# A change to a kernel

A Trainium2 kernel in Tile. Each change is traced through the code before it is run; then its result is given, and at the end why.

## The inputs

From the reference program:

~~~python
D_MODEL = 1024
BATCH = 1
SEQ = 1024
DEPTH = 1
CHUNK = 64
N_META = 16
EPS = 1e-6
POOL_GROUPS = 4
POOL_WINDOWS = (2, 4, 8, 16)
POOL_WIDTH = D_MODEL // 4
POOL_GDIM = POOL_WIDTH // POOL_GROUPS
CONV_WIDTH = D_MODEL // 4
CONV_KSIZE = 31
FOX_HEADS = 8
FOX_HEAD_DIM = 64
FOX_WIDTH = FOX_HEADS * FOX_HEAD_DIM
Q_BLOCK = 128
N_BRANCH = 3
IN_SPLITS = (POOL_WIDTH, CONV_WIDTH, CONV_WIDTH, FOX_WIDTH, FOX_WIDTH, FOX_WIDTH, FOX_HEADS, N_BRANCH * D_MODEL)
N_IN = sum(IN_SPLITS)
N_GROUPS = 4
EXPERTS_PER_GROUP = 4
N_EXPERTS = N_GROUPS * EXPERTS_PER_GROUP
TOP_K = 2
EXPERT_HIDDEN = D_MODEL // 4
MAX_STREAM_OFFSET = 4096
D_RNN = D_MODEL
LRU_BLOCK_W = 256
LRU_BLOCKS = D_RNN // LRU_BLOCK_W
CONV_W = 4
LRU_C = 8.0
MLA_HEADS = 16
V_HEAD = D_MODEL // MLA_HEADS
QK_NOPE = 64
QK_ROPE = 32
QK_HEAD = QK_NOPE + QK_ROPE
Q_LORA = 768
KV_LORA = 256
ROPE_THETA = 10000.0
N_BRANCH_2 = 2
IN_SPLITS_2 = (D_RNN, D_RNN, Q_LORA, KV_LORA, QK_ROPE, N_BRANCH_2 * D_MODEL)
def setup_inputs(seed=0):
    out = dict(first_inputs(seed))
    for name, value in second_inputs(seed + 1).items():
        if name != "x":
            out[name + "_2"] = value
    return out
def setup_inputs(seed=0):
    import zlib
    import numpy as np
    out = dict(_drawn_inputs(seed))
    spreads = {}
    factors = {'router_g_b': 3.791,
     'router_e_b': 6.258,
     'lru_ba_2': 54.642,
     'lru_bx_2': 33.655,
     'q_a_g_2': 4.033,
     'kv_a_g_2': 3.708,
     'q_norm_g_2': 4.871,
     'k_norm_g_2': 4.809,
     'router_group_b_2': 17.303,
     'router_expert_b_2': 13.926}
    for name, (base, spread) in spreads.items():
        noise = np.random.default_rng([zlib.crc32(name.encode()), seed]).standard_normal(out[name].shape)
        drawn = base * np.exp(spread * noise) if base else spread * noise
        out[name] = __import__('jax').numpy.asarray(drawn.astype(out[name].dtype))
    for name, factor in factors.items():
        out[name] = (out[name] * factor).astype(out[name].dtype)
    return out
~~~

## The kernel

This version passes the check below. Parts that the changes do not touch are left out, as marked.

~~~python
from contextlib import ExitStack
import numpy as np
import concourse.bass as bass
import concourse.tile as tile
from concourse import mybir
from concourse._compat import with_exitstack
F32 = mybir.dt.float32
F32R = mybir.dt.float32r
BF = mybir.dt.bfloat16
I32 = mybir.dt.int32
AF = mybir.ActivationFunctionType
OP = mybir.AluOpType
# ... lines 13 to 16 left out
D = 1024
# ... lines 18 to 21 left out
EPS = 1e-6
MLS, MLD, MLR = 3, 8, 18
class Side:
# ... lines 25 to 27 left out
    def add(self, tag, gen, after=-1):
        self.q.append((tag, gen, after))
    def step(self):
        tag, gen, _ = self.q[0]
        try:
            v = next(gen)
# ... lines 34 to 37 left out
        except StopIteration:
            self.q.pop(0)
# ... lines 40 to 80 left out
class Kern:
    def __init__(self, ctx, tc, A, out, dbg=None):
        self.ctx, self.tc, self.A, self.out, self.dbg_out = ctx, tc, A, out, dbg or {}
        nc = self.nc = tc.nc
        self.te, self.ve, self.ac, self.gp, self.sy = nc.tensor, nc.vector, nc.scalar, nc.gpsimd, nc.sync
        ent = ctx.enter_context
        self.cst = ent(tc.tile_pool(name="cst", bufs=1))
        self.slab = ent(tc.tile_pool(name="slab", bufs=1))
# ... lines 89 to 93 left out
        self.LD, self.LS = 3, 1
# ... lines 95 to 97 left out
        return self.slab.tile([128, SLOT], dt, name="s4", tag="s4", bufs=41)
    def h(self, dt=F32):
        return self.slab.tile([128, 512], dt, name="s2", tag="s2", bufs=8)
# ... lines 101 to 105 left out
    def s(self, n, dt=F32, tag="sm", bufs=12):
        return self.slab.tile([128, n], dt, name=f"{tag}{n}", tag=f"{tag}{n}", bufs=bufs)
# ... lines 108 to 114 left out
    def w_emit(self, i):
        loads, n, pool = self.wq[i]
        st = self.t()
        for dst, src in loads:
            if callable(src):
                src(dst(st))
            else:
                self.sy.dma_start(dst(st), src)
        self.wstage[i] = st
    def w_split(self, i):
        loads, n, pool = self.wq[i]
        st = self.wstage.pop(i)
        hi, lo = self.t(F32R), self.t(F32R)
        self.ac.activation(hi[:, :n], st[:, :n], AF.Copy)
# ... lines 129 to 133 left out
    def w_ahead(self):
        while self.wdma < min(len(self.wq), self.wi + self.LD + 1):
            self.w_emit(self.wdma)
            self.wdma += 1
        while self.wspl < min(self.wdma, self.wi + self.LS + 1):
            self.w_split(self.wspl)
            self.wspl += 1
    def w(self):
        self.w_ahead()
        r = self.wready.pop(self.wi)
        self.wi += 1
        return r
    def split(self, src, hi, lo):
        self.ac.activation(hi, src, AF.Copy)
# ... lines 148 to 151 left out
        ve, gp, A = self.ve, self.gp, self.A
# ... lines 153 to 175 left out
        gp.iota(self.io, pattern=[[1, 192]], base=0, channel_multiplier=0, allow_small_or_imprecise_dtypes=True)
        self.pcol = self.c([128, 1])
        gp.iota(self.pcol, pattern=[[1, 1]], base=0, channel_multiplier=1, allow_small_or_imprecise_dtypes=True)
        self.tid = self.c([128, 16])
        gp.iota(self.tid, pattern=[[0, 2], [1, 8]], base=0, channel_multiplier=0,
                allow_small_or_imprecise_dtypes=True)
# ... lines 182 to 206 left out
    def rstd_a(self, ss, n, width, rows=128):
        v, q = self.s(width)[:rows], self.s(width)[:rows]
        self.ve.tensor_scalar(v, ss, 1.0 / n, EPS, op0=OP.mult, op1=OP.add)
        self.ac.activation(q, v, AF.Sqrt)
        return v, q
    def rstd_b(self, v, q):
        ve = self.ve
        r = self.s(q.shape[-1])[:q.shape[0]]
        ve.reciprocal(r, q)
# ... lines 216 to 220 left out
    def rstd(self, ss, n, width, rows=128):
        return self.rstd_b(*self.rstd_a(ss, n, width, rows))
    def sumsq(self, x, ss, n=D):
        j = self.t()
        self.ac.activation(j[:x.shape[0], :n], x, AF.Square, accum_out=ss)
    def to_T(self, xs, half, g):
        for k in range(8):
# ... lines 228 to 231 left out
            self.ac.activation(self.uh[k][:, sl], ps, AF.Copy, scale=g[:, k:k + 1])
# ... lines 233 to 260 left out
    def attn_max(self, H, half):
# ... lines 262 to 264 left out
        for ii in range(4):
# ... lines 266 to 272 left out
            for j, (c0, c1, s0) in enumerate(ch):
# ... lines 274 to 280 left out
                self.ve.tensor_reduce(mx[:, ii, j:j + 1], ps[:, c0 - s0:c1 - s0], axis=AX.X, op=OP.max)
# ... lines 282 to 284 left out
        self.ve.tensor_reduce(m, mx, axis=AX.X, op=OP.max)
# ... lines 286 to 289 left out
        self.ac.activation(m8, ps[:4, :128], AF.Copy, scale=-1.0)
# ... lines 291 to 293 left out
    def attn_stream(self, units, side, lag=2):
        pend, later = [], []
        def pv(it):
            H, U, half, j, rows, c, pf, first, last = it
            if first:
                U["pv"] = self.p()
            o = U["pv"]
            self.mm(o[:66, c:], H["v"](j)[:rows], pf[:rows, c:], first, last and not c)
            if last:
# ... lines 303 to 305 left out
                f = H["done"](half, U.pop("pv"))
                if f:
                    later.append([8, f])
        for u, (tag, geth, half) in enumerate(units):
            side.unit = u
            side.ensure(tag)
            H = geth()
# ... lines 313 to 315 left out
            U = {}
            for n, j in enumerate(order):
# ... lines 318 to 337 left out
                while len(pend) > lag:
                    pv(pend.pop(0))
                for x in later:
                    x[0] -= 1
                while later and later[0][0] <= 0:
                    later.pop(0)[1]()
        while pend:
            pv(pend.pop(0))
        for x in later:
            x[1]()
    def attn_evac(self, y, hh, half, pv, rl):
        self.ac.activation(y[hh * 64:hh * 64 + 64, half * 512:half * 512 + 512], pv[:64, :], AF.Copy)
        r = 32 * (2 * hh + half)
        self.ac.activation(rl[r:r + 1, :], pv[64:65, :], AF.Copy)
# ... lines 352 to 357 left out
    def plan_one(self):
        A = self.A
# ... lines 360 to 394 left out
    def u_one(self):
        A = self.A
        self.uh = [self.t(F32R) for _ in range(8)]
        self.ul = [self.t(F32R) for _ in range(8)]
# ... lines 399 to 401 left out
        for half in range(2):
            xs = []
            ss = self.s(4)
            for i in range(4):
                xt = self.t()
                r0 = (half * 4 + i) * 128
                self.sy.dma_start(xt[:, :D], x[r0:r0 + 128, :])
                xs.append(xt)
                self.sumsq(xt[:, :D], ss[:, i:i + 1])
            r = self.rstd(ss, D, 4)
# ... lines 412 to 415 left out
        self.sy.dma_start(mt[:NM, :D], A["meta"])
        ss = self.s(4)
        self.sumsq(mt[:NM, :D], ss[:NM, 0:1])
        r = self.rstd(ss[:NM, 0:1], D, 1, NM)
# ... lines 420 to 423 left out
        for k in range(8):
            pk = ps[:, k * NM:(k + 1) * NM]
            self.ac.activation(self.uh[k][:, 0:NM], pk, AF.Copy, scale=g[:, k:k + 1])
            self.ve.scalar_tensor_tensor(self.ul[k][:, 0:NM], pk, g[:, k:k + 1], self.uh[k][:, 0:NM],
                                         op0=OP.mult, op1=OP.subtract)
    def v_one(self):
        A, ve, ac = self.A, self.ve, self.ac
        V = self.V = [self.t() for _ in range(5)]
# ... lines 432 to 434 left out
        for grp in range(2):
            W = [self.w() for _ in range(2)]
            nc_, a = (264, 8) if grp == 0 else (256, 0)
            for b in range(9):
# ... lines 439 to 451 left out
                ac.activation(hv[:, :, 0:64], pv, AF.Copy)
# ... lines 453 to 458 left out
    def forget(self, fg):
        ve, ac = self.ve, self.ac
# ... lines 461 to 465 left out
        ve.tensor_tensor(w, w, x, op=OP.min)
        ac.activation(w, w, AF.Exp)
        self.log1p(w, u, l, z)
        ve.tensor_scalar(z, x, 0.0, None, op0=OP.min)
# ... lines 470 to 472 left out
        for b in range(9):
# ... lines 474 to 477 left out
            ac.activation(fr[:8, c0:c0 + rows], ps[:8, :rows], AF.Copy, scale=-1.0)
        F = self.t()
        on = self.t()
        ve.memset(on[:8, :1040], 1.0)
        ve.tensor_tensor_scan(F[:8, :1040], on[:8, :1040], fr[:8, :1040], 0.0, op0=OP.mult, op1=OP.add)
        Fh, Fl = self.t(F32R), self.t(F32R)
        self.split(F[:8, :1040], Fh[:8, :1040], Fl[:8, :1040])
# ... lines 485 to 487 left out
    def log1p(self, w, u, l, z):
        ve = self.ve
        ve.tensor_scalar(u, w, 1.0, None, op0=OP.add)
        self.ac.activation(l, u, AF.Ln)
        ve.tensor_scalar(u, u, -1.0, None, op0=OP.add)
        ve.tensor_scalar(z, u, 0.0, None, op0=OP.is_equal)
        ve.tensor_add(u, u, z)
        ve.reciprocal(u, u)
# ... lines 496 to 499 left out
    def kq_one(self):
        ac = self.ac
        r = []
        for meta in (True, False):
# ... lines 504 to 506 left out
            for ps, n in ((pm, NM), (pa, 512), (pb, 512)):
                if ps is not None:
                    ac.activation(t[:, c0:c0 + n], ps[:, :n], AF.Copy)
# ... lines 510 to 512 left out
    def sets(self, r0, r1):
        st = [self.t(F32R) for _ in range(4)]
# ... lines 515 to 517 left out
    def sums(self):
        self.MX = [[self.slab.tile([128, 4, 3], F32, name="mx", tag="mx", bufs=4) for _ in range(2)]
                   for _ in range(2)]
# ... lines 521 to 526 left out
    def prep_one(self, KQ, SE, h, half, Hs):
        ac, ve = self.ac, self.ve
        k, q = KQ[h // 2]
        rs = slice((h % 2) * 64, (h % 2) * 64 + 64)
        if half == 0:
            qA, qB, kA, kB = SE[h % 2]
            H = Hs[h] = dict(n=h, qA=qA, qS=qB, kA=kA, kS=kB, KM=66, KF=67, sh=NM, mQ=self.mQ1, mT=self.mT1,
# ... lines 534 to 539 left out
        H = Hs[h]
        if half and h % 2:
            KQ.pop(h // 2)
        a, b = ((0, 528), (528, 1040))[half]
        ac.activation(H["kA"][0:64, a:b], k[rs, a:b], AF.Copy)
# ... lines 545 to 548 left out
        ac.activation(H["qA"][0:64, a:b], q[rs, a:b], AF.Copy, scale=0.125)
# ... lines 550 to 552 left out
        ac.activation(H["qS"][64:128, a:b], q[rs, a:b], AF.Copy, scale=0.125)
        yield 400
    def make_ys(self):
        self.ys = {}
        z = self.t()
        self.ve.memset(z, 0.0)
        for lay in self.lays:
            ys = self.ys[lay.E] = self.d([lay.RB + lay.MS * 128, D], F32, f"ys{lay.E}")
            for b in range(lay.MS):
                if b % 3 == 0:
                    yield
                self.sy.dma_start(ys[lay.RB + b * 128:lay.RB + (b + 1) * 128, :], z[:, :D])
    def attn_one(self):
        self.ycs = self.d([4, 128, T], F32, "ycs")
        Hs, Y = {}, {}
        def done(half, pv, h):
# ... lines 569 to 573 left out
            if hh and half:
                Y.pop(pr)
                rr = self.h()
                self.ve.reciprocal(rr, rl)
# ... lines 578 to 585 left out
        for pr in range(4):
            if pr == 2:
                self.LD, self.LS = 1, 0
                SE[0] = self.sets(64, 67)
                for half in range(2):
                    for _ in prep(0, half):
                        pass
            if pr == 3:
                for half in range(2):
                    for _ in self.attn_max(Hs[0], half):
                        pass
# ... lines 597 to 600 left out
    def attn_units(self, heads, prep, Hs, done):
        side = Side(0.5)
        def mx(h, half):
            yield from self.attn_max(Hs[h], half)
        units = []
        for n, h in enumerate(heads):
            def geth(h=h, end=n == len(heads) - 1):
                H = Hs[h]
                if end:
                    self.LD, self.LS = 3, 1
# ... lines 611 to 623 left out
    def conv_pool_in(self):
        A, ac, ve = self.A, self.ac, self.ve
        cw = self.cw = self.c([128, 2, 31])
        for c in range(2):
            self.gp.dma_start(cw[:, c, :], A["conv_w"][0][:, c * 128:(c + 1) * 128].rearrange("k p -> p k"))
        self.cgl, self.cpl = [], []
        for c in range(2):
# ... lines 631 to 634 left out
            for ps, c0, n in ((vm, 14, NM), (va, 30, 512), (vb, 542, 512)):
                ac.activation(tv[:, c0:c0 + n], ps[:, :n], AF.Copy)
# ... lines 637 to 649 left out
        for c in range(2):
            pa, pb, pm = self.projT(self.w(), True)
            a = self.t()
            for ps, c0, n in ((pm, 0, NM), (pa, NM, 512), (pb, NM + 512, 512)):
                ac.activation(a[:, c0:c0 + n], ps[:, :n], AF.Copy)
            self.cpl.append(a)
    def conv_one(self):
        A, ac, ve, cw = self.A, self.ac, self.ve, self.cw
        cb, lg, lb = (self.col(A[n][0], 2) for n in ("conv_b", "conv_ln_g", "conv_ln_b"))
        y = []
        for c in range(2):
            gl, a = self.cgl[c], self.t()
            ve.tensor_scalar(a[:, :T], gl[:, 0:T], cw[:, c, 0:1], cb[:, c:c + 1], op0=OP.mult, op1=OP.add)
            yield 700
            for k in range(1, 31):
                ve.scalar_tensor_tensor(a[:, :T], gl[:, k:k + T], cw[:, c, k:k + 1], a[:, :T],
# ... lines 666 to 669 left out
        for half in range(2):
# ... lines 671 to 683 left out
            ve.tensor_scalar(v, ps, EPS, None, op0=OP.add)
            ac.activation(r, v, AF.Sqrt)
            ve.reciprocal(r, r)
# ... lines 687 to 706 left out
        A, ac, ve = self.A, self.ac, self.ve
# ... lines 708 to 745 left out
    def merge_one(self):
        ac, ve = self.ac, self.ve
# ... lines 748 to 754 left out
        def branch(W, o, ys, nk, g, first, m):
            pa, pb = self.ytile(W, o, ys, nk)
            for ps, half in ((pa, 0), (pb, 1)):
                sl = slice(half * 512, half * 512 + 512)
                if first:
# ... lines 760 to 763 left out
        def gate():
            pa, pb, _ = self.projT(self.w())
# ... lines 766 to 772 left out
        for m in range(8):
            next(zero, None)
            next(zero, None)
# ... lines 776 to 780 left out
        for _ in zero:
            pass
# ... lines 783 to 794 left out
    def ytile(self, W, o, ys, nk):
        wh, wl = W
        pa, pb = self.p(), self.p()
        for k in range(nk):
            ks = slice(o + k * 128, o + k * 128 + 128)
            for w, j in ((wh, 0), (wh, 1), (wl, 0)):
                f, e = k == 0 and w is wh and j == 0, k == nk - 1 and w is wl
                self.mm(pa, w[:, ks], ys[k][j][:, 0:512], f, e)
                self.mm(pb, w[:, ks], ys[k][j][:, 512:1024], f, e)
# ... lines 804 to 806 left out
    def mix_out(self, resid, g_ffn, wr_g, wr_e, br_g, br_e, lay, tag):
        ac, ve, te = self.ac, self.ve, self.te
# ... lines 809 to 822 left out
        self.hk = []
        def load(half):
            st = []
            for c in range(4):
                t = self.t()
                for j in range(2):
                    self.sy.dma_start(t[:, j * 512:j * 512 + 512], self.ms[2 * c + j][:, half * 512:half * 512 + 512])
# ... lines 830 to 835 left out
        def router(i, h, r):
            vT = self.t()
            for q in range(2):
# ... lines 839 to 842 left out
                ac.activation(vT[:, q * 512:(q + 1) * 512], ps, AF.Copy)
# ... lines 844 to 847 left out
        def row(i):
            h = self.t()
            self.sy.dma_start(h[:, :D], resid[i * 128:i * 128 + 128, :])
            self.hk.append(h)
# ... lines 852 to 855 left out
        for i in range(8):
# ... lines 857 to 862 left out
            h = self.hk[i]
# ... lines 864 to 889 left out
            if i > 5:
                next(ch, None)
            ve.tensor_add(h[:, 0:512], h[:, 0:512], p0)
            ve.tensor_add(h[:, 512:1024], h[:, 512:1024], p1)
            ss = self.s(1)
            self.sumsq(h[:, :D], ss)
            r = self.rstd(ss, D, 1)
# ... lines 897 to 902 left out
            if i == 5:
                ch = self.choose(L, lay, 0, 4, R_)
                next(ch)
            if i == 7:
                ch = self.choose(L, lay, 4, 7, R_)
                next(ch)
        self.LS, self.LD = 0, 6 * lay.NP - 1
        self.w_ahead()
        router(*pend)
        next(ch)
        c7 = self.choose(L, lay, 7, 8, R_)
        next(c7)
        next(ch, None)
        next(c7)
        next(c7, None)
        ch = c7 = None
        return vs, self.route(L, lay, R_, tag)
    def choose(self, L, lay, t0, t1, R):
        ac, ve, te = self.ac, self.ve, self.te
# ... lines 922 to 924 left out
        arena, at = self.t(), [0]
# ... lines 926 to 936 left out
        def red(x, op, o=None):
            o = mk() if o is None else o
            ve.tensor_reduce(o, x, axis=AX.X, op=op)
            return o
        def first(x, m, k, oh):
            io = self.io[:, None, :k].to_broadcast([128, n, k])
            e = mk(k)
            ve.tensor_tensor(e, x, bc(m, k), op=OP.is_equal)
            ve.scalar_tensor_tensor(e, io, float(-k), e, op0=OP.add, op1=OP.mult)
            i = red(e, OP.min)
            ve.scalar_tensor_tensor(oh, io, float(-k), bc(i, k), op0=OP.add, op1=OP.is_equal)
            return oh
        ts = slice(t0, t1)
        gl = L[:, ts, 0:4]
        ohg = first(gl, red(gl, OP.max, R["gm"][:, ts]), 4, mk(4))
# ... lines 952 to 955 left out
        ohs = [first(es, red(es, OP.max, R["m1"][:, ts]), EG, mk(EG))]
        ve.scalar_tensor_tensor(es, ohs[0], NEG, es, op0=OP.mult, op1=OP.add)
        ohs.append(first(es, red(es, OP.max, R["m2"][:, ts]), EG, mk(EG)))
        for k in range(2):
            ve.tensor_tensor(R["A"][:, k, ts, :].rearrange("p t (g j) -> p t g j", g=4),
                             ohg[:, :, :, None].to_broadcast([128, n, 4, EG]),
                             ohs[k][:, :, None, :].to_broadcast([128, n, 4, EG]), op=OP.mult)
        ve.tensor_tensor(R["Ab"][:, ts, :], R["A"][:, 0, ts, :], R["A"][:, 1, ts, :], op=OP.add)
        for t in range(t0, t1):
            ve.tensor_tensor(R["S"][:, t + 1, :], R["S"][:, t, :], R["Ab"][:, t, :], op=OP.add)
        if t1 == 8:
            ve.tensor_copy(R["S"][:, 9, :], R["S"][:, 8, :])
        yield
        cum = self.p()
        te.matmul(cum[:, :n * E], self.onesb, R["S"][:, ts, :].rearrange("p t e -> p (t e)"), start=True, stop=False)
        te.matmul(cum[:, :n * E], self.upper, R["Ab"][:, ts, :].rearrange("p t e -> p (t e)"), start=False, stop=True)
        bt = self.slab.tile([128, 2 * SLOT], BF, name="s4", tag="s4", bufs=41)
        C2 = bt[:, :4 * n * E].rearrange("p (k t c e) -> p k t c e", k=2, t=n, c=2)
        R1 = bt[:, 4 * n * E:4 * n * E + 2 * n * W].rearrange("p (k t r) -> p k t r", k=2, t=n)
        for k in range(2):
# ... lines 976 to 979 left out
            ac.activation(C2[:, k, :, 0, :], Ak, AF.Copy, scale=self.pcol[:, 0:1])
        for k in range(2):
            ve.tensor_tensor(C2[:, k, :, 1, :], R["A"][:, k, ts, :], bc(self.tid[:, ts], E), op=OP.mult)
# ... lines 983 to 989 left out
    def route_new(self, lay):
        E, sm, ve, gp = lay.E, self.slab, self.ve, self.gp
# ... lines 992 to 1002 left out
        R["S"] = bt[:, 8 * E:18 * E].rearrange("p (t e) -> p t e", e=E)
        R["ec"] = bt[:, 18 * E:18 * E + 1]
        gp.memset(R["S"][:, 0, :], 0.0)
        gp.tensor_scalar(up, self.pcol, float(E), None, op0=OP.is_ge)
        gp.tensor_scalar(R["wc"], up, 127.0, 1.0, op0=OP.mult, op1=OP.add)
        gp.tensor_scalar(pm, up, float(-E), None, op0=OP.mult)
        gp.tensor_tensor(pm, pm, self.pcol, op=OP.add)
# ... lines 1010 to 1027 left out
    def route(self, L, lay, R, tag):
        ve, te = self.ve, self.te
# ... lines 1030 to 1037 left out
        te.matmul(tr[:E2, 0:E], self.onesb[:, :E2], R["S"][:, 8, :], start=True, stop=True)
        te.matmul(tr[:E2, E:E + 2], R["S"][:, 8:10, :].rearrange("p t e -> p (t e)"), self.onesb[:, 0:2],
# ... lines 1040 to 1043 left out
        ve.tensor_scalar(cmp, kr, kc, None, op0=OP.is_gt)
        ve.tensor_reduce(pos, cmp, axis=AX.X, op=OP.add)
# ... lines 1046 to 1058 left out
    def route_rest(self, L, lay, R, tag, r, tr, ar, bt):
        ac, ve, te, gp = self.ac, self.ve, self.te, self.gp
        E, MS, RB = lay.E, lay.MS, lay.RB
# ... lines 1062 to 1073 left out
        for t, c in ((R["cap"], cap), (R["base"], base)):
            ve.tensor_tensor(tmp, perm, t[:E], op=OP.mult)
            ve.tensor_reduce(c, tmp, axis=AX.X, op=OP.add)
        ve.tensor_sub(nov, n, cap)
        ve.tensor_scalar(nov, nov, 0.0, 127.0, op0=OP.max, op1=OP.add)
# ... lines 1079 to 1081 left out
        for _ in range(4):
# ... lines 1083 to 1089 left out
        for _ in range(4):
# ... lines 1091 to 1095 left out
        at = self.t()
# ... lines 1097 to 1105 left out
        tok = [mk(16) for _ in range(3)]
        Af = R["A"].rearrange("p k t e -> p (k t) e")
        for j in range(3):
            big = self.t()[:, :16 * E].rearrange("p (a e) -> p a e", e=E)
            ve.tensor_tensor(big, Af, tab[:, j, None, :].to_broadcast([128, 16, E]), op=OP.mult)
            ve.tensor_reduce(tok[j], big, axis=AX.X, op=OP.add)
# ... lines 1112 to 1116 left out
        ve.tensor_tensor(cap, rk, cap, op=OP.is_ge)
# ... lines 1118 to 1120 left out
        slot = sm.tile([128, 16], I32, name="slot", tag="slot", bufs=1)
# ... lines 1122 to 1133 left out
        ac.activation(C2[:, :, 0, :], C1, AF.Copy, scale=self.pcol[:, 0:1])
# ... lines 1135 to 1137 left out
        R1 = self.slab.tile([128, 2 * SLOT], BF, name="s4", tag="s4", bufs=41)[:, :2048]
# ... lines 1139 to 1143 left out
        for _ in range(4):
# ... lines 1145 to 1156 left out
        cw = sm.tile([128, 16], F32, name="cw", tag="cw", bufs=1)
# ... lines 1158 to 1161 left out
        ve.tensor_reduce(pg, dg, axis=AX.X, op=OP.add)
        ve.reciprocal(pg, pg)
        ve.tensor_sub(d, R["m2"], R["m1"])
        ac.activation(d, d, AF.Exp)
        ve.tensor_scalar(q, d, 1.0, None, op0=OP.add)
        ve.reciprocal(q, q)
        ve.tensor_mul(cw[:, 0:8], pg, q)
        ve.tensor_mul(cw[:, 8:16], cw[:, 0:8], d)
# ... lines 1170 to 1174 left out
        ve.tensor_reduce(ei, cmp, axis=AX.X, op=OP.add)
# ... lines 1176 to 1178 left out
        ve.tensor_scalar(p4, self.pcol, 4.0, None, op0=OP.mult)
# ... lines 1180 to 1186 left out
        r.update(slot=slot, nr=nr, lix=lix, cw=cw, wi=wi)
    def plan_moe(self, w1, w3, w2, lay, box):
# ... lines 1189 to 1193 left out
        def src(a, p, k):
            if p < lay.NP:
                return a[p, k]
            def go(dst):
# ... lines 1198 to 1201 left out
                self.sy.dma_start(dst, a[bass.ds(val[p], 1), k].rearrange("o p f -> (o p) f"))
# ... lines 1203 to 1207 left out
                self.w_add([(al, src(a2, p, k2))], 1024, k2 == 1)
    def moe(self, r, vs):
        ac, ve, te, gp = self.ac, self.ve, self.te, self.gp
        lay = r["lay"]
        ys = self.ys[lay.E]
        X, Hn, HT, XG, WK = {}, {}, {}, {}, {}
        def gather(b):
            XG[b] = []
            for j, (s, n) in enumerate(lay.units(b)):
                x = self.t()
                gp.indirect_dma_start(out=x[:n, :D], out_offset=None, in_=vs,
                                      in_offset=bass.IndirectOffsetOnAxis(ap=r["idx"][:n, j, b:b + 1], axis=0))
                XG[b].append((x[:n], self.idn[:n, :n], s, n))
        def xT(b):
            X[b] = []
            for x, idn, s, n in XG.pop(b):
                xh, xl = self.t(F32R), self.t(F32R)
                m = 512 // n
                for q in range(0, 8, m):
                    ps, w = self.p(), min(m, 8 - q) * n
                    for k in range(q, min(q + m, 8)):
                        te.transpose(ps[:, (k - q) * n:(k - q + 1) * n], x[:, k * 128:(k + 1) * 128], idn)
                    sl = slice(q * n, q * n + w)
                    ac.activation(xh[:, sl], ps[:, :w], AF.Copy)
                    ve.tensor_sub(xl[:, sl], ps[:, :w], xh[:, sl])
                X[b].append((xh, xl, s, n))
        def up(b):
            U = X.pop(b)
            P = [self.p() for _ in U]
            for kk in range(4):
                wh, wl = self.w()
                next(gen, None)
                for k in range(2):
                    for ps, (xh, xl, s, n) in zip(P, U):
                        ks = slice((2 * kk + k) * n, (2 * kk + k + 1) * n)
                        for x, w in ((xh, wh), (xh, wl), (xl, wh)):
                            rhs = w[:, :1024].rearrange("p (w k h) -> p w k h", w=2, k=2)[:, :, k, :]
                            te.matmul(ps[:n].rearrange("p (w h) -> p w h", w=2), x[:, ks], rhs,
                                      start=kk == 0 and k == 0 and x is xh and w is wh,
                                      stop=kk == 3 and k == 1 and x is xl)
            Hn[b] = []
            for ps, (_, _, s, n) in zip(P, U):
                h = self.h()
                ac.activation(h[:n, 0:256], ps[:n, 0:256], AF.Silu)
                ve.tensor_mul(h[:n, 256:512], h[:n, 0:256], ps[:n, 256:512])
                Hn[b].append((h, s, n))
        def hT(b):
            HT[b] = []
            for h, s, n in Hn.pop(b):
                ps = self.p()
                for k in range(2):
                    te.transpose(ps[:, k * n:(k + 1) * n], h[:n, 256 + k * 128:256 + (k + 1) * 128], self.idn[:n, :n])
                t = self.h(F32R)
                ac.activation(t[:, 0:2 * n], ps[:, 0:2 * n], AF.Copy)
                ve.tensor_sub(t[:, 256:256 + 2 * n], ps[:, 0:2 * n], t[:, 0:2 * n])
                HT[b].append((t, s, n))
        def down(b):
            W = WK.pop(b)
            for t, s, n in HT.pop(b):
                p0, p1 = self.p(), self.p()
                for k in range(2):
                    wh, wl = W[k]
                    hh, hl = t[:, k * n:k * n + n], t[:, 256 + k * n:256 + k * n + n]
                    for a, w in ((hh, wh), (hh, wl), (hl, wh)):
                        f, e = k == 0 and a is hh and w is wh, k == 1 and a is hl
                        self.mm(p0[:n], a, w[:, 0:512], f, e)
                        self.mm(p1[:n], a, w[:, 512:1024], f, e)
                y = self.t()
                ac.activation(y[:n, 0:512], p0[:n], AF.Copy)
                ac.activation(y[:n, 512:1024], p1[:n], AF.Copy)
                gp.dma_start(ys[s:s + n, :], y[:n, :D])
        O = lay.order
        gen = r.pop("gen")
        gather(O[0])
        gather(O[1])
        xT(O[0])
        for i, b in enumerate(O):
            if i + 2 < len(O):
                gather(O[i + 2])
            if i + 1 < len(O):
                xT(O[i + 1])
            if i:
                hT(O[i - 1])
            up(b)
            WK[b] = [self.w() for _ in range(2)]
            if i:
                down(O[i - 1])
        hT(O[-1])
        down(O[-1])
        return ys
    def moe_rest(self, r, vs, ys, w1, w3, w2):
        ac, ve, te, gp = self.ac, self.ve, self.te, self.gp
        lay = r["lay"]
        g1 = w1.rearrange("e (p kk k) h -> (e p kk) (k h)", kk=4, k=2)
        g3 = w3.rearrange("e (p kk k) h -> (e p kk) (k h)", kk=4, k=2)
        g2 = w2.rearrange("e r d -> (e r) d")
        def gather(dst, src, ix):
            gp.indirect_dma_start(out=dst, out_offset=None, in_=src,
                                  in_offset=bass.IndirectOffsetOnAxis(ap=ix, axis=0))
        n = self.nc.values_load(r["nr"][0:1, 0:1], min_val=0, max_val=lay.MS)
        with self.tc.For_i(0, n, 1) as i:
            ix, wx = self.s(1, I32, tag="lx", bufs=1), self.s(6, I32, tag="lw", bufs=1)
            ve.tensor_copy(ix, r["lix"][:, bass.ds(i, 1)])
            ve.tensor_copy(wx, r["wi"][:, bass.ds(i, 1), :].rearrange("p o c -> p (o c)"))
            x = self.t()
            gather(x[:, :D], vs, ix[:, 0:1])
            xh, xl = self.t(F32R), self.t(F32R)
            for q in range(2):
                ps = self.p()
                for k in range(4):
                    kk = 4 * q + k
                    te.transpose(ps[:, k * 128:(k + 1) * 128], x[:, kk * 128:(kk + 1) * 128], self.idn)
                self.split(ps, xh[:, q * 512:q * 512 + 512], xl[:, q * 512:q * 512 + 512])
            ps = self.p()
            for kk in range(4):
                st, wh, wl = self.t(), self.t(F32R), self.t(F32R)
                gather(st[:, 0:512], g1, wx[:, kk:kk + 1])
                gather(st[:, 512:1024], g3, wx[:, kk:kk + 1])
                self.split(st[:, :D], wh[:, :D], wl[:, :D])
                for k in range(2):
                    ks = slice((2 * kk + k) * 128, (2 * kk + k) * 128 + 128)
                    for a, w in ((xh, wh), (xh, wl), (xl, wh)):
                        te.matmul(ps.rearrange("p (w h) -> p w h", w=2), a[:, ks],
                                  w[:, :1024].rearrange("p (w k h) -> p w k h", w=2, k=2)[:, :, k, :],
                                  start=kk == 0 and k == 0 and a is xh and w is wh,
                                  stop=kk == 3 and k == 1 and a is xl)
            h = self.h()
            ac.activation(h[:, 0:256], ps[:, 0:256], AF.Silu)
            ve.tensor_mul(h[:, 256:512], h[:, 0:256], ps[:, 256:512])
            ps = self.p()
            for k in range(2):
                te.transpose(ps[:, k * 128:(k + 1) * 128], h[:, 256 + k * 128:256 + (k + 1) * 128], self.idn)
            t = self.h(F32R)
            self.split(ps[:, 0:256], t[:, 0:256], t[:, 256:512])
            p0, p1 = self.p(), self.p()
            for k in range(2):
                st, wh, wl = self.t(), self.t(F32R), self.t(F32R)
                gather(st[:, :D], g2, wx[:, 4 + k:5 + k])
                self.split(st[:, :D], wh[:, :D], wl[:, :D])
                hh, hl = t[:, k * 128:k * 128 + 128], t[:, 256 + k * 128:256 + k * 128 + 128]
                for a, w in ((hh, wh), (hh, wl), (hl, wh)):
                    f, e = k == 0 and a is hh and w is wh, k == 1 and a is hl
                    self.mm(p0, a, w[:, 0:512], f, e)
                    self.mm(p1, a, w[:, 512:1024], f, e)
            y = self.t()
            ac.activation(y[:, 0:512], p0, AF.Copy)
            ve.tensor_copy(y[:, 512:1024], p1)
            self.sy.dma_start(ys[bass.ds(i * 128 + lay.RB, 128), :], y[:, :D])
    def fetch(self, i, r, ys):
        t = []
        for k in range(2):
            y = self.t()
            self.gp.indirect_dma_start(out=y[:, :D], out_offset=None, in_=ys,
                                       in_offset=bass.IndirectOffsetOnAxis(
                                           ap=r["slot"][:, 8 * k + i:8 * k + i + 1], axis=0))
            t.append(y)
        return t
    def combine(self, i, r, t):
        h = self.hk[i]
        for k in range(2):
            self.ve.scalar_tensor_tensor(h[:, :D], t[k][:, :D], r["cw"][:, 8 * k + i:8 * k + i + 1], h[:, :D],
                                         op0=OP.mult, op1=OP.add)
        return h
    def plan_two(self):
        A = self.A
        wk = A["w_in_2"][0].rearrange("(k p) c -> p k c", p=128)
        def colt(c0):
            self.w_add([(lambda t: t[:, :1024].rearrange("p (k c) -> p k c", k=8), wk[:, :, c0:c0 + 128])], 1024)
        wa = A["lru_wa_2"][0].rearrange("b (i p) j -> b p i j", p=128)
        wx = A["lru_wx_2"][0].rearrange("b (i p) j -> b p i j", p=128)
        for hb in range(4):
            for base in (0, 1024):
                for c in (2 * hb, 2 * hb + 1):
                    colt(base + c * 128)
            self.w_add([(lambda t: t[:, 0:512].rearrange("p (i j) -> p i j", i=2), wa[hb]),
                        (lambda t: t[:, 512:1024].rearrange("p (i j) -> p i j", i=2), wx[hb])], 1024)
            for base in (4128, 3104):
                for c in (2 * hb, 2 * hb + 1):
                    colt(base + c * 128)
        for c in range(6):
            colt(2048 + c * 128)
        for k0, nk in ((0, 3), (3, 3), (6, 2)):
            self.w_add([(lambda t, nk=nk: t[:, :288 * nk].rearrange("p (k c) -> p k c", k=nk),
                         wk[:, k0:k0 + nk, 2816:3104])], 288 * nk)
        wq = A["w_uq_2"][0].rearrange("(k p) c -> p k c", p=128)
        wv = A["w_ukv_2"][0].rearrange("(k p) c -> p k c", p=128)
        for g in range(4):
            for j in range(3):
                self.w_add([(lambda t: t[:, :768].rearrange("p (k c) -> p k c", k=2),
                             wq[:, 2 * j:2 * j + 2, g * 384:(g + 1) * 384])], 768)
        for g in range(4):
            self.w_add([(lambda t: t[:, :1024].rearrange("p (k c) -> p k c", k=2),
                         wv[:, :, g * 512:(g + 1) * 512])], 1024)
# ... lines 1401 to 1407 stand in the diff
        self.x2 = self.d([T, D], F32, "x2")
# ... lines 1409 to 1464 stand in the diff
        self.dbg("x2", self.x2)
    def lru(self):
        A, ac, ve = self.A, self.ac, self.ve
        cw = self.c([128, 8, 4])
        for k in range(4):
            self.gp.dma_start(cw[:, :, k], A["conv_w_2"][0][k].rearrange("(c p) -> p c", p=128))
        cb, ba, bx, lam = (self.col(A[n][0], 8) for n in ("conv_b_2", "lru_ba_2", "lru_bx_2", "lru_lambda_2"))
        w, u, l, z = (self.s(8, tag="la", bufs=4) for _ in range(4))
        ve.tensor_scalar(w, lam, -1.0, None, op0=OP.mult)
        ve.tensor_tensor(w, w, lam, op=OP.min)
        ac.activation(w, w, AF.Exp)
        self.log1p(w, u, l, z)
        ve.tensor_scalar(z, lam, -1.0, 0.0, op0=OP.mult, op1=OP.max)
        ve.tensor_add(l, l, z)
        sp = self.c([128, 8])
        ve.tensor_scalar(sp, l, -4.0, None, op0=OP.mult)
        self.yas = self.d([8, 128, T], F32, "yas")
        self.g1s = self.d([8, 128, T], F32, "g1s")
        side = Side(0.7, 4000.0)
        def rec(c, r, x, g, gr):
            th, om, sq = self.t(), self.t(), self.t()
            ac.activation(th[:, :T], r[:, :T], AF.Tanh, scale=sp[:, c:c + 1])
            ve.tensor_scalar(om[:, :T], th[:, :T], -1.0, 1.0, op0=OP.mult, op1=OP.add)
            ac.activation(sq[:, :T], th[:, :T], AF.Sqrt, scale=-1.0)
            yield 700
            for half in range(2):
                sl = slice(half * 512, half * 512 + 512)
                ve.reciprocal(om[:, sl], om[:, sl])
                yield 3300
            ve.tensor_mul(x[:, :T], x[:, :T], g[:, :T])
            yield 1150
            ve.scalar_tensor_tensor(sq[:, :T], sq[:, :T], 2.0, om[:, :T], op0=OP.mult, op1=OP.mult)
            yield 1150
            ve.tensor_mul(x[:, :T], x[:, :T], sq[:, :T])
            yield 1150
            ve.scalar_tensor_tensor(th[:, :T], th[:, :T], 1.0, om[:, :T], op0=OP.add, op1=OP.mult)
            yield 1150
            ve.tensor_tensor_scan(r[:, :T], th[:, :T], x[:, :T], 0.0, op0=OP.mult, op1=OP.add)
            yield 1150
            if c == 0:
                self.dbg("lru0", r[:, :T])
            ve.tensor_mul(gr[:, :T], gr[:, :T], r[:, :T])
            yield 1150
        def fin(c, g, gr):
            ve.tensor_mul(g[:, :T], g[:, :T], gr[:, :T])
            self.gp.dma_start(self.yas[c], g[:, :T])
            yield 1150
        def gate(bias=None):
            pa, pb, _ = self.projT(self.w())
            g = self.t()
            ac.activation(g[:, 0:512], pa, AF.Sigmoid)
            ac.activation(g[:, 512:1024], pb, AF.Sigmoid)
            return g
        self.hook = side.pull
        def proj():
            if self.pre:
                W, pa = self.pre.pop(0)
                return pa, self.proj_half(W, 1)
            return self.projT(self.w())[:2]
        for hb in range(4):
            xa, xs, gr = [], [], []
            for c in (2 * hb, 2 * hb + 1):
                pa, pb = proj()
                xr = self.t()
                self.gp.memset(xr[:, 0:4], 0.0)
                ac.activation(xr[:, 4:516], pa, AF.Copy)
                ac.activation(xr[:, 516:1028], pb, AF.Copy)
                a = self.t()
                ve.tensor_scalar(a[:, :T], xr[:, 4:4 + T], cw[:, c, 3:4], cb[:, c:c + 1], op0=OP.mult, op1=OP.add)
                for k in (2, 1, 0):
                    ve.scalar_tensor_tensor(a[:, :T], xr[:, 1 + k:1 + k + T], cw[:, c, k:k + 1], a[:, :T],
                                            op0=OP.mult, op1=OP.add)
                hi, lo = self.t(F32R), self.t(F32R)
                self.split(a[:, :T], hi[:, :T], lo[:, :T])
                xa.append(a)
                xs.append((hi, lo))
            xr = a = hi = lo = None
            for c in (2 * hb, 2 * hb + 1):
                pa, pb = proj()
                g = self.t()
                ac.activation(g[:, 0:512], pa, AF.Gelu_apprx_tanh)
                ac.activation(g[:, 512:1024], pb, AF.Gelu_apprx_tanh)
# ... lines 1547 to 1577 left out
    def rotary(self):
        A, ac, ve, lt = self.A, self.ac, self.ve, self.lt
# ... lines 1580 to 1590 left out
        ang = next(an)
# ... lines 1592 to 1599 left out
        for shift in (0.25, 0.0):
            k = next(an)
# ... lines 1602 to 1604 left out
            r = next(an)
# ... lines 1606 to 1611 left out
            o = next(an)
# ... lines 1613 to 1625 left out
    def latents(self):
        A, ac, ve = self.A, self.ac, self.ve
# ... lines 1628 to 1632 left out
        for c in range(6):
            pa, pb, _ = self.projT(self.w())
            hi, lo = self.t(F32R), self.t(F32R)
            for ps, half in ((pa, 0), (pb, 1)):
                sl = slice(half * 512, half * 512 + 512)
                ac.activation(hi[:, sl], ps, AF.Copy, scale=gq[:, c:c + 1])
# ... lines 1639 to 1653 left out
        self.LD, self.LS = 1, 0
        W.append(self.w())
        sk = [self.s(4, tag="lk", bufs=2) for _ in range(2)]
        kt = [self.t(), self.t()]
        def fin(half):
            r = self.rstd(sk[half], 256, 4)
# ... lines 1660 to 1662 left out
            for c in range(2):
# ... lines 1664 to 1671 left out
                ac.activation(hi[:, sl], ps, AF.Copy, scale=gv[:, c:c + 1])
                ve.scalar_tensor_tensor(lo[:, sl], ps, gv[:, c:c + 1], hi[:, sl], op0=OP.mult, op1=OP.subtract)
            kt[half] = None
        for i in range(8):
# ... lines 1676 to 1686 left out
            ac.activation(kt[i // 4][:, (i % 4) * 256:(i % 4) * 256 + 256], ps[:, :256], AF.Copy)
# ... lines 1688 to 1693 left out
        ss = self.s(8, tag="lt", bufs=2)
        ve.tensor_copy(ss, ps[:, :16].rearrange("p (t o) -> p t o", o=2)[:, :, 0])
        self.rq = lt[:, 1024:1032]
        ve.tensor_copy(self.rq, self.rstd(ss, 768, 8))
# ... lines 1698 to 1703 left out
        ve.tensor_reduce(self.kss, q[:, :256].rearrange("p (t c) -> p t c", t=8), axis=AX.X, op=OP.add)
# ... lines 1705 to 1713 left out
    def rope(self, x1, x2, tb, o1, o2, a, n):
        ve = self.ve
# ... lines 1716 to 1721 left out
        for j, x in enumerate((x1, x2, x1, x2)):
            ve.tensor_tensor(v[j], x, tb[j], op=OP.mult)
        ve.tensor_tensor(o1, v[0], v[1], op=OP.subtract)
        ve.tensor_tensor(o2, v[2], v[3], op=OP.add)
    def q_two(self):
        ac, ve = self.ac, self.ve
        self.qd = self.d([8, 2, 128, 4, 192], F32, "qd")
        for g in range(4):
            W = [self.w() for _ in range(3)]
            for ip in range(4):
# ... lines 1732 to 1737 left out
                for ii in range(2):
# ... lines 1739 to 1748 left out
                    ac.activation(q[:, ii * 384:ii * 384 + 384], pq[:, :384], AF.Copy, scale=self.rq[:, i:i + 1])
                sq = self.t()
                ac.activation(sq[:, :768], q[:, :768], AF.Square)
                ve.tensor_reduce(st, sq[:, :768].rearrange("p (a c) -> p a c", c=96), axis=AX.X, op=OP.add)
                r = self.rstd(st, 96, 8)
# ... lines 1754 to 1757 left out
                for pr in range(2):
                    self.sy.dma_start(self.qd[2 * g + pr, ip // 2, :, 2 * (ip % 2):2 * (ip % 2) + 2, :],
                                      qv[:, :, 2 * pr:2 * pr + 2, :].rearrange("p i h c -> p i (h c)"))
        self.qc = None
    def kv_two(self):
        ac, ve = self.ac, self.ve
        self.kd = self.d([8, 2, 128, 4, 192], F32, "kd")
        self.v2 = [self.t() for _ in range(8)]
# ... lines 1766 to 1768 left out
        def stage1(g, W, S):
            S["st"] = st = self.s(32, tag="st", bufs=2)
            for ip in range(4):
                k = self.t()
                kv = k[:, :768].rearrange("p (i h c) -> p i h c", i=2, h=4)
                for ii in range(2):
# ... lines 1775 to 1784 left out
                    ac.activation(kv[:, ii, :, 0:64], pkv[:, :, 0:64], AF.Copy)
                    vv = self.v2[i][:, g * 264:g * 264 + 264].rearrange("p (h c) -> p h c", h=4)
                    ac.activation(vv[:, :, 0:64], pkv[:, :, 64:128], AF.Copy)
# ... lines 1788 to 1790 left out
                ve.tensor_reduce(sv, s2.rearrange("p (i h c) -> p i h c", i=2, h=4), axis=AX.X, op=OP.add)
                S[ip] = kv
                yield
        def stage2(g, S):
            st = S["st"]
            sv = st.rearrange("p (t h) -> p t h", t=8)
            ve.tensor_tensor(sv, sv, self.kss[:, :, None].to_broadcast([128, 8, 4]), op=OP.add)
            r = self.rstd(st, 96, 32)
            for ip in range(4):
                kv = S.pop(ip)
# ... lines 1801 to 1806 left out
                for pr in range(2):
                    self.sy.dma_start(self.kd[2 * g + pr, ip // 2, :, 2 * (ip % 2):2 * (ip % 2) + 2, :],
                                      kv[:, :, 2 * pr:2 * pr + 2, :].rearrange("p i h c -> p i (h c)"))
                yield
        prev = None
        for g in range(5):
            S = {}
            a = stage1(g, self.w(), S) if g < 4 else iter(())
            b = stage2(g - 1, prev) if g else iter(())
            prev = S
# ... lines 1817 to 1822 left out
            if g == 3:
                for half in range(2):
                    for _ in self.prep_two(RW, SE, 0, half, Hs):
                        pass
            for ip in range(4):
                next(a, None)
                next(b, None)
                if g == 3 and ip == 1:
                    for half in range(2):
                        for _ in self.attn_max(Hs[0], half):
                            pass
# ... lines 1834 to 1836 left out
    def raw_two(self, RW, pr, half):
        r = []
        for src in (self.kd, self.qd):
            t = self.t()
            self.sy.dma_start(t[:, :768], src[pr, half].rearrange("p i c -> p (i c)"))
            r.append(t)
        RW[(pr, half)] = r
    def prep_two(self, RW, SE, h, half, Hs):
        ac, ve = self.ac, self.ve
        pr, hh = divmod(h, 2)
        if half == 0:
            qA, qB, kA, kB = SE[hh]
            H = Hs[h] = dict(n=h, qA=qA, qB=qB, kA=kA, kB=kB, KM=96, KF=97, sh=0, mQ=self.mQ2, mT=self.mT2,
# ... lines 1850 to 1853 left out
        H = Hs[h]
        sl = slice(half * 512, half * 512 + 512)
        raw = RW[(pr, half)]
        for src, a, b in ((raw[0], "kA", "kB"), (raw[1], "qA", "qB")):
# ... lines 1858 to 1864 left out
            else:
                ac.activation(H[a][:96, sl], ps[:96], AF.Copy, scale=self.qcol[:96])
# ... lines 1867 to 1874 left out
    def attn_two(self):
        ve, gp = self.ve, self.gp
# ... lines 1877 to 1879 left out
        def done(half, pv, h):
# ... lines 1881 to 1885 left out
            if hh and half:
                Y.pop(c)
                rr = self.h()
                ve.reciprocal(rr, rl)
                ya, g1 = self.t(), self.t()
                self.sy.dma_start(ya[:, :T], self.yas[c])
                self.sy.dma_start(g1[:, :T], self.g1s[c])
# ... lines 1893 to 1902 left out
    def run(self):
        A = self.A
# ... lines 1905 to 1917 left out
        self.LD, self.LS = 3, 1
# ... lines 1919 to 1924 left out
        self.LS, self.LD = MLS, MLD
        ys = self.moe(b1["r"], vs)
        self.moe_rest(b1["r"], vs, ys, A["exp_w1"][0], A["exp_w3"][0], A["exp_w2"][0])
        self.LS, self.LD = 1, 3
        self.join(b1["r"], ys)
        self.lru()
        self.LD, self.LS = 2, 2
        self.latents()
        self.LD, self.LS = 5, 3
        self.q_two()
        self.LD, self.LS = 2, 1
        self.kv_two()
        self.attn_two()
        self.LD, self.LS = 3, 1
        vs, b2["r"] = self.mix_out(self.x2, A["norm_ffn_g_2"][0], A["router_group_w_2"][0],
                             A["router_expert_w_2"][0], A["router_group_b_2"][0], A["router_expert_b_2"][0],
                             l2, "2")
        self.LS, self.LD = MLS, MLD
        ys = self.moe(b2["r"], vs)
        self.moe_rest(b2["r"], vs, ys, A["w_gate_2"][0], A["w_up_2"][0], A["w_down_2"][0])
        F = {i: self.fetch(i, b2["r"], ys) for i in range(6)}
        for i in range(8):
            h = self.combine(i, b2["r"], F.pop(i))
            self.sy.dma_start(self.out[0][i * 128:(i + 1) * 128, :], h[:, :D])
            if i + 6 < 8:
                F[i + 6] = self.fetch(i + 6, b2["r"], ys)
# ... lines 1951 to 1959 left out
def kernel(**inputs):
    import concourse.bacc as _bacc
    from concourse.bass_utils import run_bass_kernel_spmd as _run
# ... lines 1963 to 1973 left out
~~~

## The check

Each version is built for the chip and then run in the instruction-level simulator with its race detector on. The run must end, and the outputs must be finite and agree with the reference within bounds. A version can fail by a data race, a semaphore race, a deadlock, NaN or inf, wrong values, a read of memory that it has not written, or a refusal by the build. The simulator fills memory that was never written with NaN and refuses most reads of bytes that still belong to an earlier tile. Tile gives a tile its slot at its first write; tiles of one tag take their slots in the order in which the code first writes them, while other ready work may be reordered; a deadlock over slots is found when the kernel is built.

## Change 1, to the kernel above

~~~diff
--- before.py
+++ after.py
@@ -1401,7 +1401,11 @@
         for k in range(8):
             self.w_add([(lambda t: t[:, :1024], A["w_out_2"][0][k * 128:(k + 1) * 128, :])], 1024)
     def join(self, r, ys):
-        A, ve = self.A, self.ve
+        A, ve, ac = self.A, self.ve, self.ac
+        F, X, Q = {}, {}, {}
+        AH = 4
+        for i in range(AH):
+            F[i] = self.fetch(i, r, ys)
         fg = self.t()
         self.bcast(A["final_g"], D, fg)
         g = self.col(A["norm_mix_g_2"][0], 8)
@@ -1409,56 +1413,76 @@
         self.uo = 0
         self.uh = [self.t(F32R) for _ in range(8)]
         self.ul = [self.t(F32R) for _ in range(8)]
-        F, S, X = {}, {}, {}
-        AH = 4
-        for i in range(AH):
-            F[i] = self.fetch(i, r, ys)
+        cw = r["cw"]
         def first(i, ss):
             h, (y0, y1) = self.hk[i], F.pop(i)
-            cw = r["cw"]
             ve.scalar_tensor_tensor(h[:, :D], y0[:, :D], cw[:, i:i + 1], h[:, :D], op0=OP.mult, op1=OP.add)
+            yield
             ve.scalar_tensor_tensor(h[:, :D], y1[:, :D], cw[:, 8 + i:9 + i], h[:, :D], op0=OP.mult, op1=OP.add)
             self.sumsq(h[:, :D], ss[:, i % 2:i % 2 + 1])
+            yield
             ve.tensor_tensor(y0[:, :D], h[:, :D], fg[:, :D], op=OP.mult)
             self.sumsq(y0[:, :D], ss[:, 2 + i % 2:3 + i % 2])
             X[i] = (y0, y1)
             if i + AH < 8:
                 F[i + AH] = self.fetch(i + AH, r, ys)
-        def factors(ss):
-            q = self.rstd(ss[:, 0:2], D, 2)
-            w = self.s(2)
-            ve.tensor_mul(w, q, q)
+            yield
+        def second(p, ss):
+            f = [self.s(2) for _ in range(6)]
+            def rstd(x, v, q, o):
+                ve.tensor_scalar(v, x, 1.0 / D, EPS, op0=OP.mult, op1=OP.add)
+                ac.activation(q, v, AF.Sqrt)
+                yield
+                ve.reciprocal(o, q)
+                yield
+                ve.tensor_mul(q, o, o)
+                yield
+                ve.tensor_mul(q, q, v)
+                yield
+                ve.tensor_scalar(q, q, -0.5, 1.5, op0=OP.mult, op1=OP.add)
+                yield
+                ve.tensor_mul(o, o, q)
+                yield
+            v, q, o, w, o2, t = f
+            yield from rstd(ss[:, 0:2], v, q, o)
+            ve.tensor_mul(w, o, o)
+            yield
             ve.tensor_mul(w, w, ss[:, 2:4])
-            t = self.rstd(w, D, 2)
-            ve.tensor_mul(t, t, q)
-            return q, t
-        def second(i, q, t):
-            x, z = X.pop(i)
-            h = self.hk[i]
-            self.ac.activation(z[:, :D], x[:, :D], AF.Copy, scale=t[:, i % 2:i % 2 + 1])
-            ve.tensor_scalar(h[:, :D], x[:, :D], q[:, i % 2:i % 2 + 1], None, op0=OP.mult)
-            self.sy.dma_start(self.x2[i * 128:(i + 1) * 128, :], h[:, :D])
-            self.hk[i] = z
+            yield
+            yield from rstd(w, v, q, o2)
+            ve.tensor_mul(t, o2, o)
+            yield
+            for i in (2 * p, 2 * p + 1):
+                x, z = X.pop(i)
+                h = self.hk[i]
+                ac.activation(z[:, :D], x[:, :D], AF.Copy, scale=t[:, i % 2:i % 2 + 1])
+                self.gp.tensor_scalar(h[:, :D], x[:, :D], o[:, i % 2:i % 2 + 1], None, op0=OP.mult)
+                self.sy.dma_start(self.x2[i * 128:(i + 1) * 128, :], h[:, :D])
+                self.hk[i] = z
+            yield
+        def drain(g):
+            for _ in g or ():
+                pass
         self.pre = []
-        for p in range(5):
-            if p < 4:
-                ss = self.s(4)
-                first(2 * p, ss)
-            if p:
-                q, t = factors(prev)
-            if p < 4:
-                first(2 * p + 1, ss)
-            if p:
-                second(2 * p - 2, q, t)
-                second(2 * p - 1, q, t)
-            prev = ss
+        sec = None
+        for p in range(4):
+            ss = self.s(4)
+            for i in (2 * p, 2 * p + 1):
+                for _ in first(i, ss):
+                    for _ in range(3):
+                        if sec and next(sec, 1):
+                            sec = None
+            drain(sec)
+            sec = second(p, ss)
+            if p == 1:
+                pass
             if p == 2:
                 self.to_T(self.hk[0:4], 0, g)
-            if p == 3:
                 self.hk[0:4] = [None] * 4
                 for _ in range(4):
                     W = self.w()
                     self.pre.append((W, self.proj_half(W, 0)))
+        drain(sec)
         self.to_T(self.hk[4:8], 1, g)
         X = None
         h = z = self.hk = None
~~~

### Trace

1. The diff, hunk by hunk.
 - Top of `join`: adds `ac`, dicts `F, X, Q`, `AH = 4`. The eight gather tiles (tag s4) are now fetched before `fg`.
 - `first` becomes a generator with three yields. Same h, y0, y1, ss columns and s4 scratch in `sumsq`.
 - `factors` and the old `second` become one generator, `second(p, ss)`, with six `self.s(2)` tiles (tag sm2, 12 slots). The rsqrt is written inline. The x2 scaling moves from VectorE to `self.gp.tensor_scalar`.
 - The driver becomes four trips, stepping `sec` up to three times per yield of `first`.
 - The clearing of `hk[0:4]` and the four `self.w()`/`proj_half` calls move from p == 3 to p == 2, and `drain(sec)` follows the loop.

2. Fetch order. `self.fetch(i, r, ys)` reads `r["slot"]` and `ys`, both complete in code order before `join` is called, so the same dependencies on `ys` are tracked. `fg` is written by `bcast` before its first use in `first(0)`. `cw = r["cw"]` is bound before any generator starts. `Q` is unused.

3. Stepping. `next(sec, 1)` returns None at a yield, which is falsy, and 1 at the end, which sets `sec = None`. Yields in `second`: six in the first `rstd`, one after `w = o*o`, one after the product with ss, six in the second `rstd`, one after `t`, one at the tail: 16. The end needs 17 calls. One trip offers 2 × 3 × 3 = 18. So `second(p-1)` ends inside trip p, and `drain(None)` loops over `()`. No work is lost.

4. Does `to_T(self.hk[0:4], 0, g)` at p == 2 see z tiles? `second(0)` finishes in trip 1 and sets hk[0], hk[1]; `second(1)` finishes in trip 2, setting hk[2], hk[3]. `sec = second(2, ss)` is created but has not run. All four are z. After the loop, `second(2)` ran in trip 3 and `drain(sec)` completes `second(3)`, so hk[4:8] are z before the second `to_T`.

5. Do the factors read complete sums? `ss` of pair p gets columns 0, 1 from h and 2, 3 from y0, at `i % 2`. Both `first` generators are exhausted before `second(p, ss)` is created, and ss is passed as a parameter, so rebinding in the next trip does no harm.

6. Arithmetic. `v = x/D + EPS`, `q = sqrt(v)`, `o = 1/q`, then `q = o*o*v`, `q = 1.5 - 0.5q`, `o = o*q`: one Newton step towards 1/sqrt(v). Then `w = o*o*ss[2:4]` is the sum of squares of the scaled row, the second call yields `o2`, and `t = o2*o`. Old code: `w = q*q*ss`, `t = rstd(w)*q`. These agree. The lines of `rstd_b` after the reciprocal are left out; the inline form stands on its own algebra. v and q are reused by the second call after `o` is final, and o is untouched by it. Outputs: z = x·t, h = x·o, as before.

7. New operand: `gp.tensor_scalar(h, x, o[:, i%2], None, op0=mult)`. h, x and o are SBUF tiles in fp32, all from partition 0. The Trainium skill bars GpSimd from PSUM, and none is touched. The kernel already issues `gp.tensor_scalar` elsewhere with float scalars; a [128,1] scalar operand is the one new form, and no stated rule forbids it. Its write to h follows h's readers (`sumsq`, the fg product), and the DMA to x2 reads after it; those are tile accesses that Tile orders with semaphores.

8. sm2 slots. `second(1)` and `second(2)` hold 6 + 6 = 12 of 12. `second(3)` needs those of `second(1)`, whose last accessors come before. Nothing in `first` asks for a two-wide tile. That does not block.

9. s4 slots, 41 in all, with the pre block moved earlier. After `to_T` at p == 2 live tiles are: uh and ul 16, fg 1, h4..h7 4, X[4], X[5] 4, F[6], F[7] 4: 29. Fetch i+4 stops at F[7] in trip 1.
 Weights with LD 3, LS 1: at the fourth `w()` splits reach the fifth weight, 10 tiles, and 2 further stages remain: 12, or 41. If `moe` at LD 8 already ran ahead into `plan_two`, 8 stages exist: 4 pairs held, one pair ahead, 3 stages: 13, and 14 while the fifth stage is being split. That makes 43, over 41. The order of `plan_two` against `moe` is in left-out lines.

10. Is that over-demand a cycle? The next s4 writes in code order are the tail of the split and then j in `first(6)`. What frees a slot: `second(2)` gives up x4, h4, x5, h5, four tiles. It allocates no s4 tile; z is the existing y1, and its inputs are ss of trip 2 and X[4], X[5], all complete. It does not depend on `first(6)`, although the two are interleaved in code, and other ready work may pass a waiting first write. So four slots return, covering the two missing, and a j can follow and be recycled. During `to_T` itself z0..z3 are live as well: 33 plus 11 run-ahead weights is 44, three short; the same four tiles of `second(2)` cover that. The old order faced the same 44 at its `to_T`, so the relief path is of the same kind.
 Earlier peak, end of trip 1 before `second(0)` frees: X0..X3 8, F4..F7 8, hk 8, fg 1: 25, plus 11, plus j: 37. That fits.

11. PSUM. `pre` holds four outputs of `proj_half` from p == 2 until `lru`. The second `to_T` ran with those four held in the old order too. Trip 3 adds no bank user: `first` and `second` touch no PSUM.

12. `proj_half(W, 0)` reads the half-0 columns of uh and ul, written by the `to_T` just above it. `X = None` and `self.hk = None` come after the last use; `lru` takes `self.pre` in the same order of weights.

13. Weighing. Indices, generator counts, algebra and readers close. The riskiest places are the s4 pressure at p == 2, closed by `second` allocating no s4 tile (`x, z = X.pop(i)`), and the pointer scalar on GpSimd, which no rule refuses. The forecast is that the version passes, with a slot deadlock at build as the leading alternative.

Verdict before the run: it passes the check (chance of passing: 77 in 100).

### Result

The version deadlocked.

~~~text
DeadlockException: Deadlock detected!
Tile s4_10026 (needed by I-10028, InstTensorTensor from kernel.py::132) is waiting for a slot of tag 's4' (without tag= or offset=, a tile's tag is its name) of pool 'slab' (bufs=41); all of that tag's slots are held by s4_10025, s4_6215, s4_6332, s4_6447, s4_6566, s4_9457, s4_9469, s4_9482, s4_9484, s4_9485, s4_9497, s4_9499, s4_9500, s4_9503, s4_9505, s4_9506, s4_9763, s4_9768, s4_9769, s4_9770, s4_9771, s4_9772, s4_9773, s4_9774, s4_9775, s4_9776, s4_9777, s4_9778, s4_9779, s4_9780, s4_9781, s4_9782, s4_9783, s4_9792, s4_9796, s4_9807, s4_9811, s4_9836, s4_9840, s4_9861, s4_9865.
If the tiles on a line above must be live at the same time, raise bufs= for their tag or give some of them another tag.
  line 1994, in kernel: with tile.TileContext(nc) as tc:
~~~

## Trying a fix

The 41 holders of tag s4 match uh and ul (16), fg, h4 to h7, the gathered pairs of rows 4 to 7 (8), 11 weight tiles left by `moe`, and s4_10025, likely the split's hi. The waiting s4_10026 is likely its lo. With MLS 3, three pairs and five stages are ready, so the first two `self.w()` in `join` split nothing. The third needs hi and lo: 29 + 13 = 42. The four slots of x4, h4, x5, h5 return only in `second(2)`, coded after this block. Step 10 relied on that work passing the wait; the run shows it did not. The `self.w()` loop moved to p == 2 set it off. A repair must put the third call after `second(2)`; the first two can stay.

~~~diff
--- before.py
+++ after.py
@@ -1480,5 +1480,6 @@
                 self.to_T(self.hk[0:4], 0, g)
                 self.hk[0:4] = [None] * 4
-                for _ in range(4):
+            if p > 1:
+                for _ in range(2):
                     W = self.w()
                     self.pre.append((W, self.proj_half(W, 0)))
~~~

At p == 2 the weights stay at 11 tiles, so trip 3 runs at 40 plus one scratch of `sumsq`, exactly 41. At p == 3 `second(2)` has ended, leaving 25 tiles; the two splits bring at most 14 weight tiles, 39 in all. The order of weights and of `self.pre` is unchanged, and only two projection outputs stay in PSUM over trip 3. The risks are the full count in trip 3 and the untested GpSimd pointer scalar. Chance of passing: 82 in 100.

The patched version passed the check.

The run confirms that the patch cures the slot shortage; the version was not run on a chip. It gives up part of the change: two of the four `self.w()` calls are back at `p == 3`. "A repair must put the third call after `second(2)`" is too strong: fewer run-ahead tiles would lower the same count. The run also passed the GpSimd pointer scalar. It did not measure the full count of trip 3. The message places the waiting write at line 132, inside the left-out lines 129 to 133 that end `w_split`; this fits its being the split's lo, but the line itself is not printed.

## Why change 1 failed

Before the change the four weights were pulled at `p == 3`, after `second(4)` and `second(5)` had been emitted. The demand there was at most 25 + 14 = 39, with `fg` counted although `first(7)` is its last reader.

In the changed order the tail of `second(2)` also stands behind four `sumsq` scratch tiles of `first(6)` and `first(7)`, which are `s4` first writes themselves and queue behind the waiting one.

On a chip. The build stops while the instructions are being ordered, so no program exists and nothing reaches a chip.

The trace in hindsight. Step 9 had the shortage: "That makes 43, over 41". Its 43 belongs to the fourth `w()`; the third already asks for 42. Its milder branch, "12, or 41", left out the stage still held while the fifth weight is split: 13, or 42.

Step 10 went wrong: "other ready work may pass a waiting first write. So four slots return". It took for granted that `second(2)` could pass the waiting write; under `tc.manual_schedule()` its VectorE work, written after that write, could not. `second(2)` has 16 yields, so its freeing lines stand late in trip 3. Why the scheduler did not advance them, the message does not say.

Step 10 also said that those four tiles cover the 44 of `to_T`. They did not: `to_T` got through with them held, likely because transposes into PSUM released z0..z3 before the last `uh` and `ul` writes.

"The relief path is of the same kind" is false for the weights. The old order emitted the freeing code before the pulls, and the patched version does so again for the two pulls that split. Step 13 repeats the error when it calls the `s4` pressure closed: that `second` allocates no `s4` tile does not bring its releases forward.

To carry over. When weight pulls move ahead of the code that frees slots of the same tag, count the tag at each pull in code order, with the run-ahead tiles left by the previous phase. A slot that only later-emitted work would release may or may not return in time, so do not rely on it without a build that shows it.
